# A change to a kernel

A Trainium2 kernel in raw Bass. Each change is traced through the code before it is run; then its result is given, and at the end why.

## The inputs

From the reference program:

~~~python
D_MODEL = 2048
BATCH = 1
SEQ = 256
DEPTH = 1
CHUNK = 64
Q_BLOCK = 128
FOX_HEADS = 8
FOX_HEAD_DIM = 128
FOX_WIDTH = FOX_HEADS * FOX_HEAD_DIM
HG_HEADS = 8
HG_KEY_DIM = 128
HG_VAL_DIM = 128
HG_KW = HG_HEADS * HG_KEY_DIM
HG_VW = HG_HEADS * HG_VAL_DIM
PEER_HEADS = 8
PEER_NKEYS = 128
PEER_EXPERTS = PEER_NKEYS * PEER_NKEYS
PEER_DKEY = 256
PEER_HALF = PEER_DKEY // 2
PEER_TOPK = 16
PEER_TOK_BLOCK = 128
EPS = 1e-6
SPLIT_SIZES = (FOX_WIDTH, FOX_WIDTH, FOX_WIDTH, FOX_HEADS,
               HG_KW, HG_KW, HG_VW, HG_VW,
               D_MODEL, D_MODEL)
N_IN = sum(SPLIT_SIZES)
kernel_name = "fox_hgrn2_peer_gated_hybrid"
_drawn_inputs = setup_inputs
def setup_inputs(seed: int = 0) -> dict:
    key = jax.random.key(seed)
    ks = jax.random.split(key, 16)
    f32 = jnp.float32
    nrm = lambda k, shape, s: (jax.random.normal(k, shape, f32) * s)
    return {
        "x": nrm(ks[0], (BATCH, SEQ, D_MODEL), 1.0),
        "norm1_g": 1.0 + nrm(ks[1], (DEPTH, D_MODEL), 0.02),
        "w_in": nrm(ks[2], (DEPTH, D_MODEL, N_IN), D_MODEL ** -0.5),
        "fox_f_bias": 2.0 + nrm(ks[3], (DEPTH, FOX_HEADS), 0.1),
        "hg_lb_logits": nrm(ks[4], (DEPTH + 1, HG_KW), 0.1),
        "hg_norm_g": 1.0 + nrm(ks[5], (DEPTH, HG_VW), 0.02),
        "w_a_up": nrm(ks[6], (DEPTH, FOX_WIDTH, D_MODEL), FOX_WIDTH ** -0.5),
        "w_b_up": nrm(ks[7], (DEPTH, HG_VW, D_MODEL), HG_VW ** -0.5),
        "w_o": nrm(ks[8], (DEPTH, D_MODEL, D_MODEL), D_MODEL ** -0.5),
        "norm2_g": 1.0 + nrm(ks[9], (DEPTH, D_MODEL), 0.02),
        "peer_wq": nrm(ks[10], (DEPTH, D_MODEL, PEER_HEADS * PEER_DKEY), D_MODEL ** -0.5),
        "peer_keys": nrm(ks[11], (DEPTH, PEER_HEADS, 2, PEER_NKEYS, PEER_HALF), PEER_HALF ** -0.5),
        "peer_u": nrm(ks[12], (DEPTH, PEER_EXPERTS, D_MODEL), D_MODEL ** -0.5),
        "peer_v": nrm(ks[13], (DEPTH, PEER_EXPERTS, D_MODEL), (PEER_HEADS * PEER_TOPK) ** -0.5),
        "norm_f_g": 1.0 + nrm(ks[14], (D_MODEL,), 0.02),
    }
def setup_inputs(seed=0):
    import zlib
    import numpy as np
    out = dict(_drawn_inputs(seed))
    spreads = {}
    factors = {'norm1_g': 4.518,
     'fox_f_bias': 3.882,
     'hg_lb_logits': 8.0,
     'hg_norm_g': 21.357,
     'norm2_g': 64.0,
     'norm_f_g': 7.763}
    for name, (base, spread) in spreads.items():
        noise = np.random.default_rng([zlib.crc32(name.encode()), seed]).standard_normal(out[name].shape)
        drawn = base * np.exp(spread * noise) if base else spread * noise
        out[name] = __import__('jax').numpy.asarray(drawn.astype(out[name].dtype))
    for name, factor in factors.items():
        out[name] = (out[name] * factor).astype(out[name].dtype)
    return out
~~~

## The kernel

This version passes the check below. Parts that the changes do not touch are left out, as marked.

~~~python
import numpy as np
import concourse.bass as bass
from concourse import mybir
from contextlib import ExitStack
P = 128
S = 256
NT = S // P
D = 2048
KD = D // P
H = 8
HW = H * P
GW = 512
# ... lines 13 to 15 left out
TOPK = 16
NSEL = H * TOPK
# ... lines 18 to 25 left out
def units_of(g):
    narrow = G_AUP <= g < G_GB or (G_GB <= g < G_WO and (g - G_GB) % 2)
    return (HW if narrow else D) // P // UK
UNIT0 = [sum(units_of(i) for i in range(g)) for g in range(G_END + 1)]
LEVELS = 8
MASKED = LEVELS - 1
SLOTS = 8
# ... lines 33 to 40 stand in the diff
VHALF = (slice(0, 768), slice(768, DW))
# ... lines 42 to 55 stand in the diff
    uses = [("vectors", 0)] + [(f"h{n}", n % 2) for n in range(4)]
    for lv in range(MASKED):
# ... lines 58 to 60 left out
    for pair in range(4):
# ... lines 62 to 70 left out
def use_number(name):
    half, count = half_of(name), 0
    for other, h in USES:
        count += h == half
# ... lines 75 to 98 stand in the diff
class Chain:
    def __init__(self, engine, sem):
        self.engine, self.sem, self.n, self.turn = engine, sem, 0, 0
    def link(self, instruction):
        self.n += 1
        instruction.then_inc(self.sem, 1)
        self.engine.wait_ge(self.sem, self.n + self.turn)
# ... lines 106 to 110 left out
def build(nc, x, norm1_g, w_in, fox_f_bias, hg_lb_logits, hg_norm_g, w_a_up, w_b_up, w_o, norm2_g,
          peer_wq, peer_keys, peer_u, v_gather, v_dense, norm_f_g, out):
    fp32, u32, f32r = mybir.dt.float32, mybir.dt.uint32, mybir.dt.float32r
    ALU, ACT, AX = mybir.AluOpType, mybir.ActivationFunctionType, mybir.AxisListType
# ... lines 115 to 125 left out
    with ctx:
        def sb(name, shape, dt=fp32):
            return ctx.enter_context(nc.sbuf_tensor(name, shape, dt))
        def sem(name):
            return ctx.enter_context(nc.semaphore(name))
        ident = sb("ident", [P, P])
# ... lines 132 to 134 left out
        wff = sb("wff", [P, KD, H])
# ... lines 136 to 142 left out
        gsum = sb("gsum", [P, 2, H])
# ... lines 144 to 146 left out
        def at(name, kib, shape, dt=fp32):
            return nc.alloc_sbuf_tensor_at(name, [P, *shape], dt, offset=arena_at + int(kib * 1024))
        X = at("X", 0, [NT, D])
# ... lines 150 to 154 left out
        slots = [at(f"slots{j}", kib, [D]) for j, kib in enumerate(ROW_AT)]
# ... lines 156 to 158 left out
        N1 = at("N1", 112, [NT, D])
# ... lines 160 to 162 left out
        h2T_lo = at("h2T_lo", 128, [KD, S], f32r)
        ya_hi = at("ya_hi", 128, [H, S], f32r)
        ya_lo = at("ya_lo", 136, [H, S], f32r)
        V1 = at("V1", 144, [NT * HW])
        T1 = at("T1", 152, [16 * S])
# ... lines 168 to 181 stand in the diff
            lo, room[0] = room[0], room[0] + int(np.prod(shape)) * 4
            assert room[0] <= 16 * 1024
            return nc.alloc_sbuf_tensor_at(name, [P, *shape], dt, offset=arena_at + 96 * 1024 + lo)
        hid_sum = fox_mask[:, :].rearrange("p (t k) -> p t k", t=NT)
# ... lines 186 to 192 stand in the diff
            assert spot[0] <= 12 * 1024
# ... lines 194 to 200 stand in the diff
        o_hg = Z1[:, 0:8 * S].rearrange("p (t f) -> p t f", t=NT)
        hg_v, hg_gate = N1[:, :, 0:HW], N1[:, :, HW:D]
        fqT = Z2[:, 0:8 * S].rearrange("p (h s) -> p h s", h=H)
        fkT = Z2[:, 8 * S:16 * S].rearrange("p (h s) -> p h s", h=H)
        pqT = T2[:, D:2 * D].rearrange("p (a u s) -> p a u s", a=2, s=S)
# ... lines 206 to 223 left out
        iota_p = ff_room[:, S:S + P]
        acc = ctx.enter_context(nc.psum_tensor("acc", [P, 2, 2 * GW], fp32))
        scr = ctx.enter_context(nc.psum_tensor("scr", [P, 2, 2 * GW], fp32))
        vbank = scr[:, 1, 0:GW]
        iota_ps, iota16_ps = vbank[:, 0:P], vbank[:, P:P + TOPK]
# ... lines 229 to 234 stand in the diff
        hi_ready, lo_ready = sem("hi_ready"), sem("lo_ready")
# ... lines 236 to 259 left out
        h_used = sem("h_used")
        shifted, gate_exp, expert_ready = sem("shifted"), sem("gate_exp"), sem("expert_ready")
        granted, granted_w = sem("granted"), sem("granted_w")
# ... lines 263 to 268 stand in the diff
            sem("a_one"), sem("a_dist"), [sem("a_ready0"), sem("a_ready1_pool"), sem("a_ready1_dve"), sem("a_ready1_act")], sem("b_hot_ready"), sem("hot_used"), sem("scattered"))
        start_landed = [sem(f"start_landed{j}") for j in range(CRING)]
# ... lines 271 to 277 left out
        def _(sp):
            sp.dma_start(vec[:, :], hg_lb_logits.rearrange("l (h p) -> (l h) p", p=P)).then_inc(vec_in, 16)
            for t in (1, 0):
                sp.dma_start(X[:, t, :], x_d[:, t, :]).then_inc(x_in[t], 16)
            sp.dma_start(gain1, norm1_g.partition_broadcast(P).rearrange("q l f -> q (l f)")).then_inc(gain1_in, 16)
            def load(src, cols, m, u, wait=True):
# ... lines 284 to 294 left out
            sp.dma_start(wff[:, :, :], w_in_d[:, :, COL_FF:COL_FF + H]).then_inc(small_in, 16)
            sp.dma_start(ff_bias[:, :], fox_f_bias.rearrange("l h -> h l")).then_inc(small_in, 16)
# ... lines 297 to 302 left out
            with sp.Fori(0, 4) as i:
                for m in range(units_of(G_GB)):
                    load(w_in_d, ds(COL_GB + i * GW, GW), m, UNIT0[G_GB] + m + 6 * i)
                for m in range(units_of(G_GB + 1)):
                    load(w_b_d, ds(i * GW, GW), m, UNIT0[G_GB + 1] + m + 6 * i)
            load_loop(G_WO, 4, w_o_d, 0)
# ... lines 309 to 317 stand in the diff
            for n in range(RAWS, BLOCKS):
                sp.wait_ge(v_ready, 2 * (n - RAWS) + 2)
                sp.sem_inc(granted_w, 1)
                load_v(n)
            for n in range(2 * NT):
                t, cols = n // 2, slice(n % 2 * D // 2, (n % 2 + 1) * D // 2)
                sp.wait_ge(y_ready, n + 1)
                sp.dma_start(out_d[:, t, cols], X[:, t, cols]).then_inc(out_done, 16)
            sp.wait_ge(out_done, 16 * 2 * NT)
        @block.gpsimd
        def _(pool):
# ... lines 329 to 358 left out
            for lv in range(LEVELS):
# ... lines 360 to 362 left out
                e_lo, e_up = halves(level[lv % 2], size)
# ... lines 364 to 376 left out
            pool.wait_ge(merged_split, 4)
# ... lines 378 to 385 stand in the diff
                    pool.wait_ge(group_done, G_END)
                if uses_before(q, j):
# ... lines 388 to 421 stand in the diff
                pool.sem_inc(granted, 1)
                pool.indirect_dma_start(starts[s % CRING][:, :], None, v_gather[:, :],
                                        bass.IndirectOffsetOnAxis(ap=expert[:, s // NSEL, s % NSEL:s % NSEL + 1], axis=0)
                                        ).then_inc(start_landed[s % CRING], 16)
        @block.scalar
        def _(act):
            a = nc.scalar
            def hi(g, m, i=0, per=0):
# ... lines 430 to 433 left out
                a.activation(w_hi[:, m % 2, :, :], raw[:, m % 2, :, :], ACT.Copy).then_inc(hi_ready, 1)
# ... lines 435 to 584 left out
            for t in range(NT):
                a.activation(N1[:, t, :], N1[:, t, :], ACT.Copy, scale=stat[:, 3, t:t + 1]).then_inc(h2_ready, 1)
            hi(G_WQ + 1, 2)
            hi(G_WQ + 1, 3)
# ... lines 589 to 634 stand in the diff
                last.then_inc(a_dist, 1)
# ... lines 636 to 681 stand in the diff
                act.wait_ge(v_landed[n % RAWS], 16 * (n // RAWS + 1))
                if n >= 2:
                    act.wait_ge(v_used, 2 * (n - 2) + 2)
# ... lines 685 to 691 stand in the diff
                act.wait_ge(squared, 1 + 4 * NT + n + 1)
# ... lines 693 to 695 left out
        def _(dve):
# ... lines 697 to 699 left out
            for free in (*acc_free, gb_used):
                dve.sem_inc(free, 1)
            for free in (hot_used, scattered):
                dve.sem_inc(free, 2)
# ... lines 704 to 757 left out
            def copy_group(g, to):
                dve.wait_ge(group_done, g + 1)
                src = acc[:, g % 2, :]
                if len(to.shape) == 3:
                    src = src.rearrange("p (t n) -> p t n", t=NT)
# ... lines 763 to 828 left out
            def place(lv):
# ... lines 830 to 837 left out
                for side in range(2):
                    half = scratch(f"{stem}{'ab'[side]}")
                    to = attn[:, side * H:(side + 1) * H, :]
# ... lines 841 to 1084 left out
            def select_part(t, pair, part):
                us, hs = slice(4 * pair, 4 * pair + 4), slice(2 * pair, 2 * pair + 2)
                ks = slice(2 * pair * TOPK, 2 * (pair + 1) * TOPK)
# ... lines 1088 to 1126 left out
                if part == 7:
# ... lines 1128 to 1130 left out
                    v.tensor_copy(expert[:, t, ks], flat).then_inc(expert_ready, 1)
# ... lines 1132 to 1134 left out
            def copy_q(n):
                copy_group(G_WQ + n, T2[:, D + n % 2 * 2 * GW:D + (n % 2 + 1) * 2 * GW])
                copied(G_WQ + n)
                dve.sem_inc(q_copied, 1)
            def copy_scores(n):
                half = scratch(f"score{n}")
                for t in range(NT):
                    link(v.tensor_scalar(scores[t][:, 4 * n:4 * n + 4, :],
                                         scr[:, half, t * GW:(t + 1) * GW].rearrange("p (u n) -> p u n", n=P),
                                         stat[:, 3, t:t + 1], None, ALU.mult))
# ... lines 1145 to 1154 stand in the diff
                                       ).then_inc(row_used[j], 1)
            lo(G_WQ + 1, 0)
# ... lines 1157 to 1186 left out
            copy_q(3)
            later_part(0)
# ... lines 1189 to 1201 stand in the diff
                    token = slice(n * SC + c, n * SC + c + 1)
# ... lines 1203 to 1241 stand in the diff
                        dot(q)
                    if q % FOUR == 1:
                        for n in parts(i):
# ... lines 1245 to 1273 stand in the diff
                dve.wait_ge(start_landed[s % CRING], 16 * (s // CRING + 1))
                if s:
                    dve.wait_ge(x_added, s)
                v.scalar_tensor_tensor(out=X[:, t, 0:CW], in0=starts[s % CRING][:, :], scalar=weight[:, t, k:k + 1],
                                       in1=X[:, t, 0:CW], op0=ALU.mult, op1=ALU.add).then_inc(x_added, 1)
            low_e(0)
            for n in range(BLOCKS):
                dve.wait_ge(v_hi_ready, n + 1)
                for c, cols in enumerate(VHALF):
                    if n:
                        dve.wait_ge(v_used, 2 * (n - 1) + c + 1)
                    v.tensor_tensor(v_lo[:, cols], v_raw[n % RAWS][:, cols], v_hi[:, n % 2, cols].bitcast(fp32),
                                    ALU.subtract).then_inc(v_ready, 1)
# ... lines 1287 to 1302 left out
        def _(pe):
            t_ = nc.tensor
# ... lines 1305 to 1310 left out
            def transposed_unit(g, m, src, i=0, per=0):
# ... lines 1312 to 1316 left out
                for k in range(UK):
                    kk = m * UK + k
                    for f in range(FB):
                        to, cols = acc[:, g % 2, f * S:(f + 1) * S], slice(f * P, (f + 1) * P)
# ... lines 1321 to 1327 left out
            def natural_unit(g, m, src, i=0, per=0):
# ... lines 1329 to 1333 left out
                for k in range(UK):
                    kk = m * UK + k
                    for t in range(NT):
                        to, cols = acc[:, g % 2, t * GW:(t + 1) * GW], slice(t * P, (t + 1) * P)
# ... lines 1338 to 1354 left out
            def transpose_norm(name, n):
                half = enter(name)
                for k in range(4):
                    for t in range(NT):
                        at0 = k * S + t * P
# ... lines 1360 to 1398 left out
            to = scr[0:H, half, 0:S]
# ... lines 1400 to 1418 left out
            def hg_output(t):
                half = enter(f"o{t}")
                for h in range(H):
                    to, cols = scr[:, half, h * P:(h + 1) * P], slice(h * P, (h + 1) * P)
# ... lines 1423 to 1431 left out
            def logits(pair):
                half = enter(f"qk{pair}")
                for b in range(2):
                    h = 2 * pair + b
                    for t in range(NT):
                        at0, width = b * GW + (0, P)[t], (t + 1) * P
                        to = scr[:, half, at0:at0 + width]
# ... lines 1439 to 1540 left out
            def turn_ij(t):
                if t:
                    pe.wait_ge(gateT_ready, t)
                pe.wait_ge(expert_ready, 4 * t + 4)
# ... lines 1545 to 1581 stand in the diff
                e_cols = slice(n % 2 * P, (n % 2 + 1) * P)
                for c in range(2):
                    pe.wait_ge(v_ready, 2 * n + c + 1)
                    for t in range(NT):
                        flat = (acc, scr)[t][:, :, :].rearrange("p a n -> p (a n)")
                        eh, el = e_hi[:, n // 2 % 2, t, e_cols], e_lo[:, n // 2 % 2, t, e_cols]
                        for at0, end in VPIECES[c]:
                            to, cols = flat[:, at0:end], slice(at0, end)
# ... lines 1590 to 1614 left out
~~~

## The check

Each version is built for the chip and then run in the instruction-level simulator with its race detector on. The run must end, and the outputs must be finite and agree with the reference within bounds. A version can fail by a data race, a semaphore race, a deadlock, NaN or inf, wrong values, a read of memory that it has not written, or a refusal by the build. The simulator fills memory that was never written with NaN and refuses most reads of bytes that still belong to an earlier tile. The race detector takes semaphore waits and drains, with what follows from them, as order. Queue order serves between TensorE's matmuls and transposes, except in the row-tile case below; on another engine it does not order a compute instruction's write after an earlier compute instruction's read, whatever the distance. It also counts as data races, when nothing orders them, two engines on one PSUM bank and 32-partition quadrant, reads included; two matmuls from different row tiles of one tiling mode into one bank and quadrant; and two Pool instructions in which different Q7 cores both read or both write the same 16 partitions, the cores being counted from each operand's start partition. A wait on an engine's compute instruction covers its earlier compute instructions. Most reads of SBUF or PSUM bytes last written under another tensor's name are refused, padding included.

## Change 1, to the kernel above

~~~diff
--- before.py
+++ after.py
@@ -33,8 +33,12 @@
 GATHERS = NT * NSEL
 FOUR = 4
 GROUPS = GATHERS // FOUR
-ROW_AT = (24, 152, 32, 40, 48, 56, 64, 72, 80, 88)
-LAST_TEN = 124
+ROW_AT = (24, 152, 32, 40, 48, 56, 64, 72, 80, 88, 112, 160, 188)
+FIRST_TEN, LAST_TEN = 10, 124
+LAST_EIGHT = 204
+LATE_ROWS = (6, 7, 8, 11, 12, 9, 10)
+PHASES = (0, NSEL, NSEL + NSEL // 2, GATHERS)
+HALF = P // 2
 SC = 4
 CW = 640
 DW = D - CW
@@ -42,14 +46,17 @@
 VPIECES = (((0, 512), (512, 768)), ((768, 1024), (1024, DW)))
 BLOCKS = P
 BATCHES = P // SC
+SCATTERS = NT * BATCHES
+IN_GATHERS = SCATTERS - BATCHES // 2
 CRING = 5
 RAWS = 3
 PIECES = 4
-SPREAD_FROM, SPREAD_TWICE = 35, 57
+SPREAD_FROM, SPREAD_TWICE = 35, 43
 IJ_GROUP = 45
 ACT_WEIGHTS = SPREAD_TWICE - SPREAD_FROM
-AHEAD_FROM = 47
-PLACES = 8
+AHEAD_FROM, AHEAD = 60, 2
+PLACE_AT = (109.5, 184, 160, 162, 164, 166, 188, 190, 192, 194)
+PLACES = len(PLACE_AT)
 NEG = -1.0e30
 TANH_A, TANH_B = 0.7978845608028654, 0.044715
 def scratch_uses():
@@ -75,24 +82,32 @@
         if other == name:
             return count
 def on_pool(q):
-    return q % FOUR == FOUR - 1 and FOUR <= q < GATHERS - 1
+    return q % FOUR == FOUR - 1 and FOUR <= q < GATHERS - 1 and q != NSEL - 1
+def phase_of(q):
+    return (q >= PHASES[1]) + (q >= PHASES[2])
 def buffer_of(q):
     if q < FOUR:
         return q
     if q < LAST_TEN:
-        return (q - FOUR) % len(ROW_AT)
-    return 2 + (q - LAST_TEN) % SLOTS
+        return (q - FOUR) % FIRST_TEN
+    if q < LAST_EIGHT:
+        return 2 + (q - LAST_TEN) % SLOTS
+    return LATE_ROWS[(q - LAST_EIGHT) % len(LATE_ROWS)]
 def uses_before(q, j):
     return sum(buffer_of(p) == j for p in range(q))
 def spread(g):
-    twice = 2 * max(0, g - SPREAD_TWICE)
-    first = max(0, min(g, SPREAD_TWICE) - SPREAD_FROM) + twice
-    return range(min(BATCHES, first), min(BATCHES, first + (g >= SPREAD_FROM) + (g >= SPREAD_TWICE)))
+    def until(g):
+        late = GROUPS - SPREAD_TWICE
+        return (max(0, min(g, SPREAD_TWICE) - SPREAD_FROM)
+                + max(0, g - SPREAD_TWICE) * (IN_GATHERS - SPREAD_TWICE + SPREAD_FROM) // late)
+    return range(until(g), until(g + 1))
+def weighted_first(n):
+    return n < IN_GATHERS and (n < ACT_WEIGHTS or n % 2 == 0)
 def parts(g):
     first = 3 + g + (g + 3) // 4
     return range(min(56, first), min(56, first + 1 + (g % 4 == 0)))
 def maker(n):
-    return "dve" if n % PLACES == 7 else "act" if n % PLACES == 3 else "pool"
+    return "act" if n < AHEAD or n == 12 else "dve" if n == 9 else "pool"
 def halves(a, size):
     blocks = a.rearrange("p (n u h) -> p n u h", u=2, h=size // 2)
     return blocks[:, :, 0, :], blocks[:, :, 1, :]
@@ -168,14 +183,13 @@
         T2 = at("T2", 168, [16 * S])
         A2 = at("A2", 184, [3 * HW])
         masks = at("masks", 196, [LEVELS, P])
-        weight_of1 = at("weight_of1", 32, [P, P])
-        weight_of = [[at(f"weight_of0_{q}", kib, [P // PIECES, P]) for q, kib in enumerate((16, 128, 144, 168))],
-                     [weight_of1[:, q * P // PIECES:(q + 1) * P // PIECES, :] for q in range(PIECES)]]
+        weight_of0 = [at(f"weight_of0_{q}", kib, [P // PIECES, P]) for q, kib in enumerate((16, 128, 144, 168))]
+        weight_of1 = at("weight_of1", 32, [2, P, HALF])
         v_raw = [at(f"v_raw{n}", kib, [DW]) for n, kib in enumerate((112, 117.5, 105))]
         v_hi, v_lo = at("v_hi", 184, [2, DW], f32r), at("v_lo", 160, [DW], f32r)
         e_hi, e_lo = at("e_hi", 97, [2, NT, 2 * P], f32r), at("e_lo", 101, [2, NT, 2 * P], f32r)
         gain_f = at("gain_f", 16, [D])
-        starts = [at(f"starts{n}", kib, [CW]) for n, kib in enumerate((123, 125.5, 195, 197.5, 165.5))]
+        starts = [at(f"starts{n}", kib, [CW]) for n, kib in enumerate((123, 125.5, 197.5, 195, 165.5))]
         ff_room = at("ff_room", 200, [2 * KB])
         room = [0]
         def carve(name, *shape, dt=fp32):
@@ -186,7 +200,7 @@
         weight, gate, hid = carve("weight", NT, NSEL), carve("gate", NSEL), carve("hid", 2, NSEL)
         ijT, gateT = carve("ijT", NT, 2, P), carve("gateT", NT, P)
         hot_a, hot_b = carve("hot_a", 2, SC, P), carve("hot_b", 2, SC, P)
-        hot_a1 = [at(f"hot_a1_{n}", kib, [SC, P]) for n, kib in enumerate((160, 162, 164, 166, 184, 188, 190, 192))]
+        hot_a1 = [at(f"hot_a1_{n}", kib, [SC, P]) for n, kib in enumerate(PLACE_AT)]
         spot = [0]
         def spare(name, *shape, dt=fp32):
             lo, spot[0] = spot[0], spot[0] + int(np.prod(shape)) * 4
@@ -194,7 +208,8 @@
             return nc.alloc_sbuf_tensor_at(name, [P, *shape], dt, offset=arena_at + 184 * 1024 + lo)
         topv, topf, topi = spare("topv", 16, TOPK), spare("topf", 16, TOPK), spare("topi", 16, TOPK, dt=u32)
         best = spare("best", NT, NSEL)
-        expert = at("expert", 200, [NT, NSEL], u32)
+        expert, expert_twice = at("expert", 200, [NT, NSEL], u32), at("expert_twice", 201.5, [2, HALF], u32)
+        turned = wff[:, :, :].rearrange("p k h -> p (k h)")
         bpos, bposf, rest = spare("bpos", 3, NSEL, dt=u32), spare("bposf", 3, NSEL), spare("rest", 2 * P)
         ij = spare("ij", NT, 2, NSEL)
         q_hg, k_hg = Z1[:, 0:8 * S], Z1[:, 8 * S:16 * S]
@@ -229,6 +244,7 @@
         topf_ps = vbank[:, 144:208].rearrange("p (h c k) -> p h c k", h=2, c=2)
         top_second = vbank[:, 208:240].rearrange("p (h k) -> p h k", h=2)
         bpos_ps = vbank[:, 240:304].bitcast(u32).rearrange("p (c m) -> p c m", c=2)
+        hid_ps = scr[:, 0, 2 * P:3 * P]
         ij_ps, expert_ps = vbank[:, 304:336], vbank[:, 336:368]
         x_in, gain1_in, vec_in, small_in = [sem("x_in0"), sem("x_in1")], sem("gain1_in"), sem("vec_in"), sem("small_in")
         raw_landed = [sem("raw_landed0"), sem("raw_landed1")]
@@ -263,6 +279,7 @@
         row_landed = [sem(f"row_landed{j}") for j in range(len(ROW_AT))]
         row_used = [sem(f"row_used{j}") for j in range(len(ROW_AT))]
         h2_rows, product_ready = sem("h2_rows"), sem("product_ready")
+        experts_in, rows_in, hid_landed = sem("experts_in"), sem("rows_in"), sem("hid_landed")
         tanh_in, tanh_ready, weight_ready = sem("tanh_in"), sem("tanh_ready"), sem("weight_ready")
         ij_landed, ij_ready, gate_landed, gateT_ready = sem("ij_landed"), sem("ij_ready"), sem("gate_landed"), sem("gateT_ready")
         a_one, a_dist, a_ready, b_hot_ready, hot_used, scattered = (
@@ -309,9 +326,26 @@
             load_loop(G_WQ, 4, wq_d, 0)
             def load_v(n):
                 sp.dma_start(v_raw[n % RAWS][:, :], v_dense[:, n, :]).then_inc(v_landed[n % RAWS], 16)
+            def double_experts(pair):
+                sp.wait_ge(expert_ready, 4 + pair + 1)
+                ks = slice(2 * pair * TOPK, 2 * (pair + 1) * TOPK)
+                cs = slice(pair * TOPK, (pair + 1) * TOPK)
+                for u in range(2):
+                    for r in range(2):
+                        sp.dma_start(expert_twice[r * HALF:(r + 1) * HALF, u, cs].rearrange("p (h k) -> p h k", h=2),
+                                     expert[u * HALF:(u + 1) * HALF, 1, ks].rearrange(
+                                         "p (h r k) -> p h r k", h=2, r=2)[:, :, r, :]).then_inc(experts_in, 16)
+            double_experts(0)
+            double_experts(1)
+            sp.wait_ge(product_ready, sum(map(on_pool, range(NSEL))))
+            for r in range(2):
+                sp.dma_start(N1[r * HALF:(r + 1) * HALF, 0, :], N1[0:HALF, 1, :]).then_inc(rows_in, 16)
+            sp.wait_ge(rows_in, 32)
+            sp.dma_start(N1[0:HALF, 1, :], N1[HALF:P, 1, :]).then_inc(rows_in, 16)
+            double_experts(2)
+            double_experts(3)
             sp.wait_ge(h_used, 1)
             load_v(0)
-            sp.wait_ge(h_used, 2)
             load_v(1)
             sp.wait_ge(scattered, 2 + NT * P // SC)
             load_v(2)
@@ -378,8 +412,15 @@
             pool.dma_start(gain2, norm2_g.partition_broadcast(P).rearrange("q l f -> q (l f)")).then_inc(gain2_in, 16)
             def gather(q):
                 t, k, j = q // NSEL, q % NSEL, buffer_of(q)
-                if k % (2 * TOPK) == 0:
+                index = expert_twice[:, k // HALF, k % HALF:k % HALF + 1] if t else expert[:, 0, k:k + 1]
+                if t == 0 and k % (2 * TOPK) == 0:
                     pool.wait_ge(expert_ready, q // (2 * TOPK) + 1)
+                if t and k < HALF and k % TOPK == 0:
+                    pool.wait_ge(experts_in, 64 * (k // TOPK + 1))
+                if j == 10 and not uses_before(q, j):
+                    pool.wait_ge(product_ready, sum(map(on_pool, range(PHASES[2]))))
+                if j == 12 and not uses_before(q, j):
+                    pool.wait_ge(ij_ready, NT)
                 if q == 0:
                     pool.wait_ge(group_done, G_WQ)
                 if q == 2 * FOUR:
@@ -388,34 +429,40 @@
                     pool.wait_ge(row_used[j], uses_before(q, j))
                 pool.sem_inc(granted, 1)
                 pool.indirect_dma_start(slots[j][:, :], None, u_rows,
-                                        bass.IndirectOffsetOnAxis(ap=expert[:, t, k:k + 1], axis=0)
+                                        bass.IndirectOffsetOnAxis(ap=index, axis=0)
                                         ).then_inc(row_landed[j], 16)
             def product(q):
                 j = buffer_of(q)
                 pool.wait_ge(row_landed[j], 16 * (uses_before(q, j) + 1))
-                g.tensor_tensor(slots[j][:, :], slots[j][:, :], N1[:, q // NSEL, :], ALU.mult).then_inc(product_ready, 1)
+                if q >= NSEL:
+                    pool.wait_ge(rows_in, (32, 48)[phase_of(q) - 1])
+                g.tensor_tensor(slots[j][:, :], slots[j][:, :], N1[:, phase_of(q) // 2, :], ALU.mult
+                                ).then_inc(product_ready, 1)
             pool.wait_ge(h2_ready, NT)
             for n in range(GROUPS):
                 for q in range(FOUR * n, FOUR * n + FOUR):
                     gather(q)
                 if on_pool(FOUR * n - 1):
                     product(FOUR * n - 1)
-            pool.wait_ge(ij_ready, 2)
-            for n in range(PLACES, BATCHES):
+            for j in (11, 12):
+                pool.wait_ge(row_used[j], uses_before(GATHERS, j))
+            for n in range(AHEAD, BATCHES // 2):
                 if maker(n) == "pool":
-                    pool.wait_ge(hot_used, 2 + BATCHES + n - PLACES + 1)
+                    if n >= PLACES:
+                        pool.wait_ge(hot_used, 2 + IN_GATHERS + n - PLACES + 1)
                     pool.sem_inc(granted, 1)
                     for c in range(SC):
-                        last = g.tensor_scalar(hot_a1[n % PLACES][:, c, :], iota_p, ijT[:, 1, 0, n * SC + c:n * SC + c + 1],
+                        token = HALF + n * SC + c
+                        last = g.tensor_scalar(hot_a1[n % PLACES][:, c, :], iota_p, ijT[:, 1, 0, token:token + 1],
                                                None, ALU.is_equal)
                     last.then_inc(a_ready[1], 1)
-            pool.wait_ge(h_used, 2)
+            pool.wait_ge(h_used, 1)
             for s in range(NT * NSEL):
                 if s == NSEL:
                     pool.wait_ge(v_used, 2 * P // PIECES)
                     pool.dma_start(gain_f[:, :], norm_f_g.rearrange("(l f) -> l f", l=1).partition_broadcast(P)
                                    .rearrange("q l f -> q (l f)")).then_inc(gain_f_in, 16)
-                if s == CRING - 1:
+                if s == CRING - 2:
                     pool.wait_ge(scattered, 2 + NT * P // SC)
                 if s >= CRING:
                     pool.wait_ge(x_added, s - CRING + 1)
@@ -589,46 +636,47 @@
             with act.Fori(0, 2) as i:
                 for m in range(4):
                     hi(G_WQ + 2, m, i, 4)
-            def rows_to_psum(t):
+            def rows_to_psum(phase):
                 act.wait_ge(h2_ready, NT)
-                if t:
-                    for q in range(NSEL - SLOTS, NSEL):
+                if phase:
+                    act.wait_ge(rows_in, (32, 48)[phase - 1])
+                    for q in range(PHASES[phase] - SLOTS, PHASES[phase]):
                         if not on_pool(q):
                             act.wait_ge(row_used[buffer_of(q)], uses_before(q + 1, buffer_of(q)))
                 for half in range(2):
-                    if t == 0:
+                    if phase == 0:
                         act.wait_ge(acc_free[half], 1 + G_END // 2)
-                    a.activation(acc[:, half, :], N1[:, t, half * 2 * GW:(half + 1) * 2 * GW], ACT.Copy
+                    a.activation(acc[:, half, :], N1[:, phase // 2, half * 2 * GW:(half + 1) * 2 * GW], ACT.Copy
                                  ).then_inc(h2_rows, 1)
             def sum_product(q):
                 act.wait_ge(product_ready, sum(map(on_pool, range(q + 1))))
                 row = slots[buffer_of(q)][:, :]
                 a.activation(row, row, ACT.Copy, accum_out=hid_sum[:, q // NSEL, q % NSEL:q % NSEL + 1]
                              ).then_inc(row_used[buffer_of(q)], 1)
-            def weight_curves(t):
-                act.wait_ge(shifted, t + 1)
-                a.activation(gate[:, :], gate[:, :], ACT.Exp).then_inc(gate_exp, 1)
-                act.wait_ge(tanh_in, t + 1)
+            def weight_curves(w):
+                if w < NT:
+                    act.wait_ge(shifted, w + 1)
+                    a.activation(gate[:, :], gate[:, :], ACT.Exp).then_inc(gate_exp, 1)
+                act.wait_ge(tanh_in, w + 1)
                 a.activation(hid[:, 0, :], hid[:, 0, :], ACT.Tanh).then_inc(tanh_ready, 1)
-            def scatter_out(t, n):
-                act.wait_ge(hot_used, 2 + t * BATCHES + n + 1)
-                src = scr[:, n % 2, SC * P:2 * SC * P].rearrange("p (s a) -> p s a", a=P)
-                tokens = slice(n * SC, (n + 1) * SC)
-                if t:
-                    a.activation(weight_of1[:, :, tokens].rearrange("p a s -> p s a"), src, ACT.Copy
+            def scatter_out(m):
+                act.wait_ge(hot_used, 2 + m + 1)
+                src = scr[:, m % 2, SC * P:2 * SC * P].rearrange("p (s a) -> p s a", a=P)
+                if m >= BATCHES:
+                    if m == BATCHES:
+                        for j in range(2, 6):
+                            act.wait_ge(row_used[j], uses_before(GATHERS, j))
+                    u, at0 = divmod((m - BATCHES) * SC, HALF)
+                    a.activation(weight_of1[:, u, :, at0:at0 + SC].rearrange("p a s -> p s a"), src, ACT.Copy
                                  ).then_inc(scattered, 1)
                     return
                 for q in range(PIECES):
                     w = P // PIECES
-                    to = weight_of[t][q][:, :, tokens].rearrange("p a s -> p s a")
+                    to = weight_of0[q][:, :, m * SC:(m + 1) * SC].rearrange("p a s -> p s a")
                     last = a.activation(to, src[:, :, q * w:(q + 1) * w], ACT.Copy)
                 last.then_inc(scattered, 1)
-            def hot_first(t, n):
-                if t == 0:
-                    act.wait_ge(hot_used, 1 + n)
-                elif n >= PLACES:
-                    act.wait_ge(hot_used, 2 + BATCHES + n - PLACES + 1)
-                to = hot_a1[n % PLACES][:, :, :] if t else hot_a[:, n % 2, :, :]
+            def one_hots(to, m, last_ready):
+                t, n = divmod(m, BATCHES)
                 for c in range(SC):
                     last = a.activation(to[:, c, :], iota_p, ACT.Abs, scale=-1.0,
                                         bias=ijT[:, t, 0, n * SC + c:n * SC + c + 1])
@@ -636,46 +684,60 @@
                 made[0] += 1
                 act.wait_ge(a_dist, made[0])
                 last = a.activation(to, to, ACT.Relu, scale=-1.0, bias=1.0)
-                if t == 0 and n < ACT_WEIGHTS:
+                if weighted_first(m):
                     last.then_inc(a_one, 1)
-                    act.wait_ge(a_one, n + 1)
+                    weighed[0] += 1
+                    act.wait_ge(a_one, weighed[0])
                     for c in range(SC):
                         last = a.activation(to[:, c, :], to[:, c, :], ACT.Copy,
-                                            scale=gateT[:, 0, n * SC + c:n * SC + c + 1])
-                last.then_inc(a_ready[3 if t else 0], 1)
-            made = [0]
+                                            scale=gateT[:, t, n * SC + c:n * SC + c + 1])
+                last.then_inc(last_ready, 1)
+            def hot_first(m):
+                if m == BATCHES:
+                    act.wait_ge(gateT_ready, 2)
+                act.wait_ge(hot_used, 1 + m)
+                one_hots(hot_a[:, m % 2, :, :], m, a_ready[0])
+            def hot_late(n):
+                if n >= PLACES:
+                    act.wait_ge(hot_used, 2 + IN_GATHERS + n - PLACES + 1)
+                one_hots(hot_a1[n % PLACES][:, :, :], IN_GATHERS + n, a_ready[3])
+            made, weighed = [0], [0]
             rows_to_psum(0)
             for i in range(GROUPS):
                 if i == GROUPS // 2 - 1:
                     rows_to_psum(1)
+                if i == PHASES[2] // FOUR:
+                    rows_to_psum(2)
                 if on_pool(FOUR * i + FOUR - 1):
                     sum_product(FOUR * i + FOUR - 1)
-                if i == GROUPS // 2 + 1:
-                    weight_curves(0)
+                for w in range(NT):
+                    if i == PHASES[w + 1] // FOUR + 1:
+                        weight_curves(w)
                 if i == SPREAD_FROM:
                     act.wait_ge(gateT_ready, 1)
-                    hot_first(0, 0)
-                for n in spread(i):
-                    if n + 1 < BATCHES:
-                        hot_first(0, n + 1)
-                    scatter_out(0, n)
+                    hot_first(0)
+                for m in spread(i):
+                    if m + 1 < IN_GATHERS:
+                        hot_first(m + 1)
+                    scatter_out(m)
                 if i == AHEAD_FROM:
                     act.wait_ge(ij_ready, 2)
-                if AHEAD_FROM <= i < AHEAD_FROM + PLACES:
-                    hot_first(1, i - AHEAD_FROM)
-            weight_curves(1)
-            for n in range(BATCHES):
-                if n + 6 < BATCHES and n + 6 >= PLACES and maker(n + 6) == "act":
-                    hot_first(1, n + 6)
-                scatter_out(1, n)
+                if AHEAD_FROM <= i < AHEAD_FROM + AHEAD:
+                    hot_late(i - AHEAD_FROM)
+            weight_curves(2)
+            for n in range(BATCHES // 2):
+                if AHEAD <= n + 4 < BATCHES // 2 and maker(n + 4) == "act":
+                    hot_late(n + 4)
+                scatter_out(IN_GATHERS + n)
             act.wait_ge(scattered, 2 + NT * P // SC)
             def high_e(pair):
                 if pair >= 2:
                     act.wait_ge(v_used, 4 * pair - 4)
                 q, at0 = 2 * pair // (P // PIECES), 2 * pair % (P // PIECES)
-                for t in range(NT):
-                    last = a.activation(e_hi[:, pair % 2, t, :],
-                                        weight_of[t][q][:, at0:at0 + 2, :].rearrange("p a s -> p (a s)"), ACT.Copy)
+                a.activation(e_hi[:, pair % 2, 0, :],
+                             weight_of0[q][:, at0:at0 + 2, :].rearrange("p a s -> p (a s)"), ACT.Copy)
+                last = a.activation(e_hi[:, pair % 2, 1, :].rearrange("p (a u s) -> p u a s", a=2, u=2),
+                                    weight_of1[:, :, 2 * pair:2 * pair + 2, :], ACT.Copy)
                 last.then_inc(e_hi_ready, 1)
             high_e(0)
             for n in range(BLOCKS):
@@ -685,7 +747,7 @@
                 a.activation(v_hi[:, n % 2, :], v_raw[n % RAWS][:, :], ACT.Copy).then_inc(v_hi_ready, 1)
                 if n % 2 and n + 1 < BLOCKS:
                     high_e((n + 1) // 2)
-            junk = weight_of[1][0][:, :, :].rearrange("p a s -> p (a s)")[:, 0:D]
+            junk = weight_of1[:, 0, :, :].rearrange("p a s -> p (a s)")[:, 0:D]
             for n in range(NT):
                 act.wait_ge(y_summed, n + 1)
                 a.activation(junk, X[:, n, :], ACT.Square, accum_out=stat[:, 0, n:n + 1]).then_inc(squared, 1)
@@ -1145,10 +1207,14 @@
                 dve.sem_inc(scr_free[half], 1)
             def dot(q):
                 t, k, j = q // NSEL, q % NSEL, buffer_of(q)
-                row = N1[:, t, :]
-                if q >= FOUR and k >= 2:
-                    dve.wait_ge(h2_rows, 2 * t + 2)
+                phase = phase_of(q)
+                if q >= FOUR and q - PHASES[phase] >= 2:
+                    dve.wait_ge(h2_rows, 2 * phase + 2)
                     row = acc[:, :, :].rearrange("p a n -> p (a n)")
+                else:
+                    if phase:
+                        dve.wait_ge(rows_in, (32, 48)[phase - 1])
+                    row = N1[:, phase // 2, :]
                 dve.wait_ge(row_landed[j], 16 * (uses_before(q, j) + 1))
                 v.scalar_tensor_tensor(out=slots[j][:, :], in0=slots[j][:, :], scalar=1.0, in1=row,
                                        op0=ALU.mult, op1=ALU.mult, accum_out=hid_sum[:, t, k:k + 1]
@@ -1189,13 +1255,16 @@
             later_part(1)
             copy_scores(3)
             v.tensor_copy(iota_ps, iota_p)
+            v.tensor_copy(turned[:, 0:HALF], ident[:, HALF:P])
+            v.tensor_copy(turned[:, HALF:P], ident[:, 0:HALF])
             link(v.tensor_copy(iota16_ps, iota16[:, :]))
             later_part(2)
-            def hot_second(t, n):
-                dve.wait_ge(hot_used, t * BATCHES + 1 + n)
-                if t == 0 and n < ACT_WEIGHTS:
+            def hot_second(m):
+                t, n = divmod(m, BATCHES)
+                dve.wait_ge(hot_used, 1 + m)
+                if weighted_first(m):
                     v.tensor_tensor(hot_b[:, n % 2, :, :], iota_ps.unsqueeze(1).to_broadcast([P, SC, P]),
-                                    ijT[:, 0, 1, n * SC:(n + 1) * SC].unsqueeze(2).to_broadcast([P, SC, P]),
+                                    ijT[:, t, 1, n * SC:(n + 1) * SC].unsqueeze(2).to_broadcast([P, SC, P]),
                                     ALU.is_equal).then_inc(b_hot_ready, 1)
                     return
                 for c in range(SC):
@@ -1203,39 +1272,49 @@
                     last = v.tensor_scalar(hot_b[:, n % 2, c, :], iota_ps, ijT[:, t, 1, token], gateT[:, t, token],
                                            ALU.is_equal, ALU.mult)
                 last.then_inc(b_hot_ready, 1)
-            def hot_first(n):
-                dve.wait_ge(hot_used, 2 + BATCHES + n - PLACES + 1)
+            def hot_late(n):
+                if n >= PLACES:
+                    dve.wait_ge(hot_used, 2 + IN_GATHERS + n - PLACES + 1)
+                tokens = slice(HALF + n * SC, HALF + (n + 1) * SC)
                 v.tensor_tensor(hot_a1[n % PLACES][:, :, :], iota_ps.unsqueeze(1).to_broadcast([P, SC, P]),
-                                ijT[:, 1, 0, n * SC:(n + 1) * SC].unsqueeze(2).to_broadcast([P, SC, P]),
+                                ijT[:, 1, 0, tokens].unsqueeze(2).to_broadcast([P, SC, P]),
                                 ALU.is_equal).then_inc(a_ready[2], 1)
-            def weights(t):
+            def weights(w):
+                t = min(w, 1)
                 for j in range(len(ROW_AT)):
-                    dve.wait_ge(row_used[j], uses_before((t + 1) * NSEL, j))
-                g3 = gate[:, :].rearrange("p (h k) -> p h k", h=H)
-                b3 = best[:, t, :].rearrange("p (h k) -> p h k", h=H)
-                v.tensor_tensor(g3, b3, b3[:, :, 0:1].to_broadcast([P, H, TOPK]), ALU.subtract).then_inc(shifted, 1)
-                dve.wait_ge(gate_exp, t + 1)
-                link(v.tensor_reduce(gsum[:, 0, :], g3, AX.X, ALU.add))
-                link(v.reciprocal(gsum[:, 1, :], gsum[:, 0, :]))
-                link(v.tensor_tensor(g3, g3, gsum[:, 1, :].unsqueeze(2).to_broadcast([P, H, TOPK]), ALU.mult))
-                z, w = hid_sum[:, t, :], hid[:, 0, :]
-                link(v.tensor_tensor(w, z, z, ALU.mult))
-                link(v.tensor_scalar(w, w, TANH_A * TANH_B, TANH_A, ALU.mult, ALU.add))
-                v.tensor_tensor(w, w, z, ALU.mult).then_inc(tanh_in, 1)
-                dve.wait_ge(tanh_ready, t + 1)
-                link(v.scalar_tensor_tensor(out=hid[:, 1, :], in0=w, scalar=1.0, in1=z, op0=ALU.add, op1=ALU.mult))
+                    if uses_before(PHASES[w + 1], j):
+                        dve.wait_ge(row_used[j], uses_before(PHASES[w + 1], j))
+                if w < NT:
+                    g3 = gate[:, :].rearrange("p (h k) -> p h k", h=H)
+                    b3 = best[:, t, :].rearrange("p (h k) -> p h k", h=H)
+                    v.tensor_tensor(g3, b3, b3[:, :, 0:1].to_broadcast([P, H, TOPK]), ALU.subtract).then_inc(shifted, 1)
+                    dve.wait_ge(gate_exp, w + 1)
+                    link(v.tensor_reduce(gsum[:, 0, :], g3, AX.X, ALU.add))
+                    link(v.reciprocal(gsum[:, 1, :], gsum[:, 0, :]))
+                    link(v.tensor_tensor(g3, g3, gsum[:, 1, :].unsqueeze(2).to_broadcast([P, H, TOPK]), ALU.mult))
+                z, h = hid_sum[:, 0, :], hid[:, 0, :]
+                if w:
+                    dve.wait_ge(hid_landed, w)
+                    z = hid[:, 1, :]
+                    link(v.tensor_copy(z, hid_ps))
+                link(v.tensor_tensor(h, z, z, ALU.mult))
+                link(v.tensor_scalar(h, h, TANH_A * TANH_B, TANH_A, ALU.mult, ALU.add))
+                v.tensor_tensor(h, h, z, ALU.mult).then_inc(tanh_in, 1)
+                dve.wait_ge(tanh_ready, w + 1)
+                link(v.scalar_tensor_tensor(out=hid[:, 1, :], in0=h, scalar=1.0, in1=z, op0=ALU.add, op1=ALU.mult))
                 v.scalar_tensor_tensor(out=weight[:, t, :], in0=hid[:, 1, :], scalar=0.5, in1=gate[:, :],
                                        op0=ALU.mult, op1=ALU.mult).then_inc(weight_ready, 1)
-                dve.wait_ge(weight_ready, t + 1)
+                dve.wait_ge(weight_ready, w + 1)
             def copy_ij(t):
                 dve.wait_ge(ij_landed, t + 1)
                 v.tensor_copy(ijT[:, t, :, :], scr[:, 0, 0:2 * P].rearrange("p (c s) -> p c s", c=2)
                               ).then_inc(ij_ready, 1)
                 dve.wait_ge(ij_ready, t + 1)
-            def copy_gate(t):
-                dve.wait_ge(gate_landed, t + 1)
-                v.tensor_copy(gateT[:, t, :], scr[:, 0, 0:P]).then_inc(gateT_ready, 1)
-                dve.wait_ge(gateT_ready, t + 1)
+            def copy_gate(w):
+                dve.wait_ge(gate_landed, w + 1)
+                tokens = slice(HALF if w == 2 else 0, P)
+                v.tensor_copy(gateT[:, min(w, 1), tokens], scr[:, 0, tokens]).then_inc(gateT_ready, 1)
+                dve.wait_ge(gateT_ready, w + 1)
             for i in range(GROUPS):
                 for q in range(FOUR * i, FOUR * i + FOUR):
                     if q >= FOUR and not on_pool(q):
@@ -1245,29 +1324,33 @@
                             later_part(n)
                 if i == GROUPS // 2 - 1:
                     copy_ij(0)
-                if i == GROUPS // 2 + 1:
-                    weights(0)
-                    dve.sem_inc(h_used, 1)
-                if i == GROUPS // 2 + 2:
-                    copy_gate(0)
+                for w in range(NT):
+                    if i == PHASES[w + 1] // FOUR + 1:
+                        weights(w)
+                    if i == PHASES[w + 1] // FOUR + 2:
+                        copy_gate(w)
                 if i == IJ_GROUP:
                     copy_ij(1)
-                for n in spread(i):
-                    hot_second(0, n)
-            weights(1)
+                for m in spread(i):
+                    hot_second(m)
+            weights(2)
             dve.sem_inc(h_used, 1)
-            copy_gate(1)
-            for n in range(BATCHES):
-                if n + 6 < BATCHES and n + 6 >= PLACES and maker(n + 6) == "dve":
-                    hot_first(n + 6)
-                hot_second(1, n)
+            copy_gate(2)
+            for n in range(BATCHES // 2):
+                if n + 4 < BATCHES // 2 and maker(n + 4) == "dve":
+                    hot_late(n + 4)
+                hot_second(IN_GATHERS + n)
             def low_e(pair):
                 dve.wait_ge(e_hi_ready, pair + 1)
                 q, at0 = 2 * pair // (P // PIECES), 2 * pair % (P // PIECES)
-                for t in range(NT):
-                    last = v.tensor_tensor(e_lo[:, pair % 2, t, :],
-                                           weight_of[t][q][:, at0:at0 + 2, :].rearrange("p a s -> p (a s)"),
-                                           e_hi[:, pair % 2, t, :].bitcast(fp32), ALU.subtract)
+                v.tensor_tensor(e_lo[:, pair % 2, 0, :],
+                                weight_of0[q][:, at0:at0 + 2, :].rearrange("p a s -> p (a s)"),
+                                e_hi[:, pair % 2, 0, :].bitcast(fp32), ALU.subtract)
+                blocks = "p (a u s) -> p u a s"
+                last = v.tensor_tensor(e_lo[:, pair % 2, 1, :].rearrange(blocks, a=2, u=2),
+                                       weight_of1[:, :, 2 * pair:2 * pair + 2, :],
+                                       e_hi[:, pair % 2, 1, :].bitcast(fp32).rearrange(blocks, a=2, u=2),
+                                       ALU.subtract)
                 last.then_inc(e_ready, 1)
             def add_start(s):
                 t, k = s // NSEL, s % NSEL
@@ -1545,37 +1628,54 @@
                 for c in range(2):
                     last = t_.transpose(scr[:, 0, c * P:(c + 1) * P], ij[:, t, c, :], ident[:, :])
                 last.then_inc(ij_landed, 1)
-            def turn_gate(t):
-                pe.wait_ge(ij_ready, t + 1)
-                pe.wait_ge(weight_ready, t + 1)
-                t_.transpose(scr[:, 0, 0:P], weight[:, t, :], ident[:, :]).then_inc(gate_landed, 1)
-            def scatter(t, n):
-                pe.wait_ge(scattered, t * BATCHES + 1 + n)
-                if t == 0:
-                    pe.wait_ge(a_ready[0], n + 1)
-                elif n < PLACES:
-                    pe.wait_ge(a_ready[3], n + 1)
+            def turn_gate(w):
+                pe.wait_ge(ij_ready, min(w, 1) + 1)
+                pe.wait_ge(weight_ready, w + 1)
+                t_.transpose(scr[:, 0, 0:P], weight[:, min(w, 1), :], ident[:, :]).then_inc(gate_landed, 1)
+            def fold_hid(w):
+                pe.wait_ge(ij_ready, NT)
+                pe.wait_ge(gateT_ready, w)
+                for j in range(len(ROW_AT)):
+                    if uses_before(PHASES[w + 1], j):
+                        pe.wait_ge(row_used[j], uses_before(PHASES[w + 1], j))
+                for r in range(2):
+                    rows = slice(r * HALF, (r + 1) * HALF)
+                    to = hid_ps.rearrange("p (h r k) -> p h r k", h=H, r=2)[:, :, r, :]
+                    for u in range(w):
+                        last = t_.matmul(to, (ident if u == r else turned)[rows, :],
+                                         hid_sum[rows, 1, u * HALF:(u + 1) * HALF].rearrange("p (h k) -> p h k", h=H),
+                                         start=u == 0, stop=u == w - 1)
+                last.then_inc(hid_landed, 1)
+            def scatter(m):
+                pe.wait_ge(scattered, 1 + m)
+                n = m - IN_GATHERS
+                if m < IN_GATHERS:
+                    pe.wait_ge(a_ready[0], m + 1)
                 else:
                     by = maker(n)
-                    earlier = sum(maker(m) == by for m in range(PLACES, n + 1))
-                    pe.wait_ge(a_ready[("pool", "dve", "act").index(by) + 1], earlier + (PLACES if by == "act" else 0))
-                pe.wait_ge(b_hot_ready, t * BATCHES + 1 + n)
+                    pe.wait_ge(a_ready[("pool", "dve", "act").index(by) + 1],
+                               sum(maker(e) == by for e in range(n + 1)))
+                pe.wait_ge(b_hot_ready, 1 + m)
                 for c in range(SC):
-                    last = t_.matmul(scr[:, n % 2, (SC + c) * P:(SC + c + 1) * P], hot_b[:, n % 2, c, :],
-                                     hot_a1[n % PLACES][:, c, :] if t else hot_a[:, n % 2, c, :],
+                    last = t_.matmul(scr[:, m % 2, (SC + c) * P:(SC + c + 1) * P], hot_b[:, m % 2, c, :],
+                                     hot_a[:, m % 2, c, :] if m < IN_GATHERS else hot_a1[n % PLACES][:, c, :],
                                      start=True, stop=True)
                 last.then_inc(hot_used, 1)
             pe.wait_ge(scr_free[0], use_number("score2"))
             pe.wait_ge(scr_free[1], use_number("score3"))
             turn_ij(0)
             turn_gate(0)
-            for n in range(BATCHES):
-                if n == spread(IJ_GROUP)[0]:
+            for m in range(IN_GATHERS):
+                if m == spread(IJ_GROUP)[0]:
                     turn_ij(1)
-                scatter(0, n)
-            turn_gate(1)
-            for n in range(BATCHES):
-                scatter(1, n)
+                if m == spread(PHASES[2] // FOUR + 1)[0]:
+                    fold_hid(1)
+                    turn_gate(1)
+                scatter(m)
+            fold_hid(2)
+            turn_gate(2)
+            for m in range(IN_GATHERS, SCATTERS):
+                scatter(m)
             pe.wait_ge(scattered, 2 + NT * P // SC)
             for n in range(BLOCKS):
                 pe.wait_ge(e_ready, n // 2 + 1)
~~~

### Trace

**1. The diff, hunk by hunk.**
- Constants: `ROW_AT` grows to 13 rows. `PHASES=(0,128,192,256)`, `HALF=64`, `SCATTERS=64`, `IN_GATHERS=48`, `PLACES=10`, with new `buffer_of`, `spread` and `maker`.
- Layout: `weight_of1` becomes [2,128,64] at 32 KiB; `starts` and `hot_a1` move; `expert_twice` at 201.5 KiB and `turned` over `wff` are new.
- PSUM and semaphores: `hid_ps` is `scr[:,0,256:384]`. `experts_in`, `rows_in` and `hid_landed` are new.
- SP: four `double_experts` calls and three copies inside `N1`. The wait for `h_used` 2 goes.
- Pool: gather index, row guards, phase waits, one-hots for 16 late batches, and the guard at `CRING - 2`.
- ACT: three phases, `one_hots`, `hot_first`, `hot_late`, `scatter_out(m)`, and a split `high_e`.
- DVE: `dot` by phase, `turned`, three `weights` and `copy_gate` calls, and a split `low_e`.
- PE: `fold_hid`, 48 scatters among the gathers, then 16.

**2. Schedule counts.** `until(35)=0` and `until(43)=8`. `until(64)=8+21*40//21=48`, which is `IN_GATHERS`. ACT, DVE and PE therefore agree on 48 batches, and the tail covers 48..63. `maker` gives ACT 0, 1 and 12, DVE 9, and Pool the rest below 16. ACT makes 0 and 1 at groups 60 and 61. It makes 12 at tail n=8, waiting for `hot_used >= 53`, which scatter m=50 supplies. DVE makes 9 at n=5. No cycle appears.

**3. Row buffers.** Rows 0 and 1 end before q=124. Rows 2..9 serve 124..203. Then 204..210 take rows 6, 7, 8, 11, 12, 9 and 10. Row 10 (112..120 KiB) lies on `N1[:,0]`, first written at q=210. Could phase 1 still be reading it? Pool products are covered by the `product_ready` wait at `PHASES[2]`. The ACT copy is covered through DVE's `dve.wait_ge(h2_rows, 2 * phase + 2)` and the later `row_used` waits. The suspicion closes. Row 12 (188..196) waits for `ij_ready` 2. The spares `topv`, `topf`, `topi` and `best` fill 184..188 exactly, so `best`, read by `weights(1)`, is not touched. Row 11 lies on the upper half of `T1`, whose last readers are in lines left out.

**4. Scatter storage during gathers.** `weight_of1[:,0]` is 32..64 KiB, which is rows 2..5. At m=32, `scatter_out` waits for every use of those rows; their last q is at most 203, and m=32 falls in group 56. `weight_of1[:,1]` starts at m=48, after `weights(2)` has waited for every row. Both close.

**5. Late storage.** The carved tensors end at 96+13.5=109.5 KiB, where `hot_a1_0` begins. `starts[3]` at 195 meets `hot_a1_9` (194..196), and `if s == CRING - 2:` now waits for all scatters. `starts[2]` at 197.5 clears it. `v_raw[1]` (117.5..123) meets row 10, but `h_used` 1 follows `weights(2)`, which waits for all `row_used`. These close.

**6. Copies inside `N1`.** SP waits for 30 Pool products (7, 11, ..., 123). It copies tokens 0..63 of t=1 to both halves of `N1[:,0]`, does `sp.wait_ge(rows_in, 32)`, and only then overwrites `N1[0:HALF, 1, :]`. Threshold 32 can be met only by the first two copies and 48 only by all three. Phase 0 readers precede through `row_used` and `product_ready`. This closes.

**7. The doubled expert indices.** For each u and r, the copy moves a 2x8 block from 64 partitions, so shapes match: `cs` is 16 wide and `ks` 32. Each call adds 4*16=64 to `experts_in`. The consumer is `pool.wait_ge(experts_in, 64 * (k // TOPK + 1))`, that is 64 at q=128, 128 at q=144, 192 at q=160 and 256 at q=176.

Can 64 be reached without pair 0 complete? SP runs `double_experts(0)` and then `double_experts(1)`. The only wait between them is `sp.wait_ge(expert_ready, 4 + pair + 1)`, on DVE's selection. Nothing waits for pair 0's four DMAs to land. By the `parts` formula, part 31 (t=1 pair 0) falls in group 22 and part 39 (pair 1) in group 28. Pool's q=128 is in its group 32, so both sets are normally issued before that wait.

All eight DMAs raise one semaphore. The Trainium skill's DMA page says completion is not FIFO per issuing engine, and that two DMAs in flight sharing a semaphore let an early threshold pass on the later one's increments. Pair 1's 64 can therefore meet the wait meant for pair 0.

**8. Does something else order pair 0?** `product_ready` says nothing of `experts_in`. Pool has not waited for `rows_in` when it reaches its wait at q=128. SP itself never waits on `experts_in`. The same ambiguity holds at 192 against pair 3. Only 256 is unambiguous. The suspicion stands: different increments can meet these waits, and the gather's index read is unordered with pair 0's writes. By contrast `x_in`, `row_landed`, `start_landed` and `v_landed` are kept one per slot.

**9. `fold_hid`.** Operands: `lhsT` is [64,128] of `ident` or `turned`, `rhs` is [64,8,8], and the output is a strided 64 columns of `hid_ps`. `turned[64+i,i]=1` and `turned[i,64+i]=1`, so the values are right. Each r opens and closes its own group, so the cleared bits do no harm.

Does PE queue order suffice? r=0 reads partitions 0..63 and r=1 reads 64..127, which are two row tiles of one 64-row mode. Both write all four quadrants of the bank holding `hid_ps`. Between them the loop has no wait; only the final `last.then_inc(hid_landed, 1)` exists. The Trainium skill's PSUM page says different row tiles must not access one bank and quadrant together, and the check counts it as a data race. This is a second fault, first met at `fold_hid(1)`, placed by `spread(PHASES[2] // FOUR + 1)`, group 49.

**10. Remaining places.** DVE reads `hid_ps` after `hid_landed`, and PE's next write there waits for `weight_ready` or `gateT_ready`. `vbank` is another bank, so the `iota_ps` reads do not meet it. `turned` overwrites `wff`, whose last readers are early; the reading lines are left out. `high_e` orders e as (a u s), which puts token u*64+s in its place.

**11. Weighing.** Two ordering faults stand. The `experts_in` wait at q=128 comes in Pool group 32, well before the first fold near group 49, and it needs no particular timing to be ambiguous. The row-tile write in `fold_hid` is just as plain but comes later, and is the main alternative as a first report. The forecast is a semaphore race on `experts_in`, with a data race on the `hid_ps` bank as runner-up.

Verdict before the run: it fails with a semaphore race (chance of passing: 7 in 100).

### Result

The version failed with a semaphore race.

~~~text
SemaphoreRace: Pool (I-1747) waits for semaphore $210 experts_in >= 64, which can be met by SP (I-563) (incremented it to 16), SP (I-564) (incremented it to 32), SP (I-565) (incremented it to 48), SP (I-566) (incremented it to 64) and also by SP (I-568) (incremented it to 80), SP (I-569) (incremented it to 96), SP (I-570) (incremented it to 112), SP (I-571) (incremented it to 128): on hardware the wait may pass after either.
~~~

## Trying a fix

Steps 7 and 8 found it: SP's I-563 to I-566 are pair 0 (16 to 64), I-568 to I-571 pair 1 (80 to 128), and Pool's I-1747 waits for 64. SP must await each pair before the next; step 9's unordered row tiles are mended too.

~~~diff
--- before.py
+++ after.py
@@ -328,4 +328,6 @@
                 sp.dma_start(v_raw[n % RAWS][:, :], v_dense[:, n, :]).then_inc(v_landed[n % RAWS], 16)
             def double_experts(pair):
+                if pair:
+                    sp.wait_ge(experts_in, 64 * pair)
                 sp.wait_ge(expert_ready, 4 + pair + 1)
                 ks = slice(2 * pair * TOPK, 2 * (pair + 1) * TOPK)
@@ -1295,5 +1297,5 @@
                 z, h = hid_sum[:, 0, :], hid[:, 0, :]
                 if w:
-                    dve.wait_ge(hid_landed, w)
+                    dve.wait_ge(hid_landed, 2 * w)
                     z = hid[:, 1, :]
                     link(v.tensor_copy(z, hid_ps))
@@ -1646,5 +1648,6 @@
                                          hid_sum[rows, 1, u * HALF:(u + 1) * HALF].rearrange("p (h k) -> p h k", h=H),
                                          start=u == 0, stop=u == w - 1)
-                last.then_inc(hid_landed, 1)
+                    last.then_inc(hid_landed, 1)
+                    pe.wait_ge(hid_landed, 2 * w - 1 + r)
             def scatter(m):
                 pe.wait_ge(scattered, 1 + m)
~~~

Pair n is issued only after 64 * n increments, so later increments follow those each Pool wait counts. PE finishes r=0 before r=1; two increments per fold make thresholds 1, 2, 3, 4, and DVE waits for 2 or 4. Neither wait forms a cycle, since each names work already issued. The larger risk is another fault hidden so far, likely in reused rows such as row 11 on T1, or in old uses of wff. Chance of passing: 64 in 100.

The patched version passed the check.

The run confirms that the order now built satisfies the check; a chip did not run it. The patch cures the shared count. It gives up having two pairs' index copies in flight, and holds back whatever SP issues after each new wait. The PE wait after `r=1` is more order than the row tiles need, since only `r=0` has to finish before the other. The fold hunks were not tested alone, so no run proves them needed.

## Why change 1 failed

The deciding rule is the one step 7 takes from the Trainium skill's DMA page. A wait for at least a count is safe against an increment that it did not count, and that can fill the count in a counted one's place, only when that increment is ordered after the wait or after the increments counted. Before the change no such copies existed: Pool read its index straight from `expert`, behind `expert_ready`.

On a chip a stale index in `expert_twice` would gather the wrong row. Pair 1 is issued several groups later, so the event is likely rare.

The trace in hindsight. The forecast was right, and steps 7 and 8 decided it. Step 1 is false where it gives Pool "one-hots for 16 late batches"; ACT makes 0, 1 and 12 and DVE 9, so Pool makes 12, as step 2 implies. Step 8 is false where it calls 192 ambiguous against pair 3 and says that only 256 is unambiguous. By `parts`, the last part, 55, falls in DVE's group 41, after `dot(165)`, which waits for a row that Pool gathers after its wait for 192 at q=160. SP issues pair 3 only after that part's `expert_ready`, so pair 3's increments are ordered after the wait. At 128, part 47 falls in group 35, before q=144, so pair 2 is not ordered after that wait, but SP issues it only after `sp.wait_ge(rows_in, 32)`. The first result settles only the wait for 64. Step 9's row-tile race is not shown by any run, although the patched version orders that place. The group numbers 22, 28, 35 and 41 rest partly on `later_part`, whose body is left out. Step 3's readers of row 11 and step 10's of `wff` stay unseen, though the patched version passed with both reuses in place.

To carry over. When a change makes batches of DMAs raise one semaphore and waits for a rising multiple of it, check that a later batch's increments are ordered after each wait that does not count them, or after the increments which that wait counts. Where neither holds, wait for the earlier batch before issuing the later one, or give them separate semaphores.
